# Transformer trunk with S5 state-space layer, latent attention and convolutional FFNs

A Trainium2 kernel in Tile, and a series of changes to it. Each change is traced through the code, then its result is given.

`s5` splits the 256 tokens into 32 chunks of 8 steps and handles 16 pairs of groups (`NG = 2`) in 18 trips, software-pipelined through the `part_*` functions. `part_k` builds the filter `K` of a pair of groups on TensorE, sends it through a DRAM tile `kd`, and reads it back as shifted windows `TP`. `part_v`, `part_r` and `part_h` carry the state across chunks by a scan in a rotating frame, and `part_c` adds the product of `U` with `TP` to the state term and evacuates it to `yg`. `part_d` applies Gelu, transposes `yg` and splits it into high and low parts for the GLU; attention and two FFNs follow. Tile assigns the slots and places every semaphore from the accesses to each tile.

## The inputs

The reference program's inputs, by name, type and shape:

~~~text
x: float32 [1, 256, 2048]
positions: int32 [1, 256]
norm_g: float32 [2, 4, 2048]
ssm_a_re: float32 [1, 128, 64]
ssm_a_im: float32 [1, 128, 64]
ssm_log_dt: float32 [1, 128]
ssm_b_re: float32 [1, 128, 64, 16]
ssm_b_im: float32 [1, 128, 64, 16]
ssm_c_re: float32 [1, 128, 16, 64]
ssm_c_im: float32 [1, 128, 16, 64]
ssm_d: float32 [1, 128, 16]
ssm_w_glu: float32 [1, 2048, 4096]
ssm_b_glu: float32 [1, 4096]
kv_norm_g: float32 [2048]
w_dkv: float32 [2048, 576]
ckv_norm_g: float32 [512]
w_ukv: float32 [512, 4096]
w_dq: float32 [1, 2048, 512]
cq_norm_g: float32 [1, 512]
w_uq: float32 [1, 512, 3072]
w_o: float32 [1, 2048, 2048]
ffn_w_gate: float32 [2, 2048, 5632]
ffn_w_up: float32 [2, 2048, 5632]
ffn_conv_w: float32 [2, 3, 5632]
ffn_conv_b: float32 [2, 5632]
ffn_w_down: float32 [2, 5632, 2048]
~~~

## The kernel

This version passes the check below. Parts that the changes do not touch are left out, as marked.

~~~python
import math
from contextlib import ExitStack, nullcontext
import concourse.bass as bass
import concourse.tile as tile
from concourse import mybir
from concourse._compat import with_exitstack
F32 = mybir.dt.float32
F32R = mybir.dt.float32r
I32 = mybir.dt.int32
AF = mybir.ActivationFunctionType
ALU = mybir.AluOpType
AX = mybir.AxisListType
P = 128
D = 2048
S = 256
NB = S // P
KT = D // P
NCH = D // 512
DFF = 5632
FT = DFF // P
HEADS = 16
RANK = 512
EPS = 1e-6
SCALE = 192.0 ** -0.5
MAGIC = 12582912.0
INV2PI = 1.0 / (2.0 * math.pi)
TWO_PI = 6.283185
PI_LO = 3.1415925
C1 = 6.28125
C2 = 0.0019350051879882812
C3 = 2.0 * math.pi - C1 - C2
PARTS = (6, 6, 6, 2, 2)
HOLD6 = ((0, 2), (4, 6), (10, 12), (14, 16), (8, None), (None, None))
LATE = ((1, 1), (2, 1), (3, 1), (1, 0), (2, 0), (3, 0))
HOLD = ((0, 2), (4, 6), (8, None), (None, None))
C_ID, C_PS, C_PR, C_BO, C_DM, C_MK, C_CV = 0, 128, 256, 384, 512, 528, 592
C_SG, C_NSG, C_TPI, C_FR, C_RS, C_HP, C_MH, C_END = 624, 625, 626, 627, 628, 629, 630, 638
@with_exitstack
def tile_trunk(ctx: ExitStack, tc: tile.TileContext, a: dict):
    nc = tc.nc
    act, dve, pool, pe, sync = nc.scalar, nc.vector, nc.gpsimd, nc.tensor, nc.sync
    cnt = [0]
    def T(pl, shape, dt=F32, tag=None, bufs=None):
        cnt[0] += 1
        kw = {"bufs": bufs} if bufs else {}
        return pl.tile(shape, dt, tag=tag, name=f"{tag}_{cnt[0]}", **kw)
    cp = ctx.enter_context(tc.tile_pool(name="cp", bufs=1))
    aa = ctx.enter_context(tc.tile_pool(name="aa", bufs=1))
    env = {"wp": ctx.enter_context(tc.tile_pool(name="wp", bufs=2)), "wb": 3}
    sp = ctx.enter_context(tc.tile_pool(name="sp", bufs=6))
    fp = ctx.enter_context(tc.tile_pool(name="fp", bufs=2))
    ps = ctx.enter_context(tc.tile_pool(name="ps", bufs=4, space=bass.MemoryType.PSUM))
    def wk():
        return T(ps, [P, 512], F32, "wk")
    def accb():
        return T(ps, [P, 512], F32, "acc")
    cst = T(cp, [P, C_END], F32, "cst")
    ident = cst[:, C_ID : C_ID + P]
    eps_half = cst[:, C_MH : C_MH + 8]
    def split(hi, lo, src, eng=None):
        act.activation(hi, src, AF.Copy)
        (eng or dve).tensor_tensor(lo, src, hi.bitcast(F32), op=ALU.subtract)
    def wunit(src, nk, cols, gain=None, heads=False, slots=(None, None), onpool=()):
        wp, nb = env["wp"], env["wb"]
        raw = T(wp, [P, nk, cols], F32, "raw")
        sync.dma_start(raw, src)
        out = []
        hk = max(nk // 2, 1)
        for i, h in enumerate(range(0, nk, hk)):
# ... lines 70 to 81 left out
            elif gain is None:
                split(hi, lo, raw[:, h : h + hk, :], pool if slots[i] in onpool else None)
            else:
                for k in range(hk):
                    g = gain[:, h + k : h + k + 1]
                    act.activation(hi[:, k, :], raw[:, h + k, :], AF.Copy, scale=g)
                    dve.scalar_tensor_tensor(
                        lo[:, k, :], raw[:, h + k, :], g, hi[:, k, :].bitcast(F32), op0=ALU.mult, op1=ALU.subtract
# ... lines 90 to 92 left out
    def mm3(o, lh, ll, rh, rl, first, last):
        pe.matmul(o, lh, rh, start=first, stop=False)
        pe.matmul(o, lh, rl, start=False, stop=False)
        pe.matmul(o, ll, rh, start=False, stop=last)
    def rstd(tot, width, n):
        ms = T(sp, [P, width], F32, "rs_ms")
        dve.tensor_scalar(ms, tot, 1.0 / n, EPS, op0=ALU.mult, op1=ALU.add)
        y = T(sp, [P, width], F32, "rs_y")
        pool.tensor_tensor(y, ms, eps_half[:, :width], op=ALU.pow)
        t = T(sp, [P, width], F32, "rs_t")
        dve.tensor_tensor(t, y, y, op=ALU.mult)
        dve.tensor_tensor(t, t, ms, op=ALU.mult)
        dve.tensor_scalar(t, t, -0.5, 1.5, op0=ALU.mult, op1=ALU.add)
        r = T(sp, [P, width], F32, "rs_r")
        dve.tensor_tensor(r, t, y, op=ALU.mult)
        return r
    def gain_tile(src):
        return T(env["ap"], [P, D], F32, "gb", 1), src
    def gain_load(g):
        sync.dma_start(g[0], g[1].partition_broadcast(P))
    def sq_acc(src, stat):
        w = src.shape[-1]
        junk = T(aa, [P, 512], mybir.dt.bfloat16, "junk", 1)
        act.activation(junk[:, :w], src, AF.Square, accum_out=stat)
    def rstd1(stat, n):
        w = stat.shape[-1] - 1
        pool.memset(stat[:, w : w + 1], EPS * n)
        t = T(sp, [P, 1], F32, "tot")
        dve.tensor_reduce(t, stat, axis=AX.X, op=ALU.add)
        y = T(sp, [P, 1], F32, "rs_y1")
        pool.tensor_tensor(y, t, eps_half[:, 0:1], op=ALU.pow)
        m = T(sp, [P, 1], F32, "rs_m1")
        dve.tensor_scalar(m, t, -0.5 * math.sqrt(n), None, op0=ALU.mult)
# ... lines 126 to 130 left out
    def transposed(src, hi, lo):
        pt = accb()
        ptv = pt.rearrange("p (k t) -> p k t", t=P)
        for k in range(4):
            pe.transpose(ptv[:, k, :], src[:, k * P : (k + 1) * P], ident)
        split(hi, lo, ptv)
    def finish_chunk(f, fst, tb, n, g):
        c = f[tb][:, n * 512 : (n + 1) * 512]
        sq_acc(c, fst[tb][:, n : n + 1])
        with behind(env["turn"] if tb else None):
            dve.tensor_tensor(c, c, g[0][:, n * 512 : (n + 1) * 512], op=ALU.mult)
    def post_norm(f, fst, tb, x, xst):
        r = rstd1(fst[tb], D)
        for n in range(NCH):
            c = slice(n * 512, (n + 1) * 512)
            dve.scalar_tensor_tensor(x[tb][:, c], f[tb][:, c], r, x[tb][:, c], op0=ALU.mult, op1=ALU.add)
            if xst is None:
                sync.dma_start(a["out"][tb * P : (tb + 1) * P, c], x[tb][:, c])
                continue
            sq_acc(x[tb][:, c], xst[:, n : n + 1])
    def pre_scale(xst):
        d = T(env["ap"], [P, 512], F32, "xh", 2)[:, :P]
        ins = dve.tensor_scalar(d, ident, rstd1(xst, D), None, op0=ALU.mult)
        return d, ins.ins
    def behind(ins):
        return nullcontext() if ins is None else tc.issue_after(ins)
    def pre_turn(h, d, tb, g):
        for n in range(NCH):
# ... lines 159 to 167 left out
            for k in range(4):
                gk = g[:, 4 * n + k : 4 * n + k + 1]
                act.activation(hi[:, k, :], ptv[:, k, :], AF.Copy, scale=gk)
                dve.scalar_tensor_tensor(
                    lo[:, k, :], ptv[:, k, :], gk, hi[:, k, :].bitcast(F32), op0=ALU.mult, op1=ALU.subtract
                )
    def stats(w=NCH):
        return T(sp, [P, w + 1], F32, f"st{w}")
    A = []
    def act_tiles():
        A.append(T(aa, [P, 4, 2, S], F32R, f"act{len(A)}"))
    def acts4(tb, q, ks):
        ts_ = slice(tb * P, (tb + 1) * P)
        return A[q][:, ks, 0, ts_], A[q][:, ks, 1, ts_]
    def acts(tb, kt):
        return acts4(tb, kt // 4, kt % 4)
    def pair(kt):
        return A[kt // 4][:, kt % 4]
    def f_pair():
        return [T(fp, [P, D], F32, "f") for _ in range(NB)]
    half_pi = cst[:, C_HP : C_HP + 1]
    def reduced(r, ang, n):
        dve.tensor_scalar(n, ang, INV2PI, MAGIC, op0=ALU.mult, op1=ALU.add)
        dve.tensor_scalar(n, n, MAGIC, None, op0=ALU.subtract)
        dve.scalar_tensor_tensor(r, n, -C1, ang, op0=ALU.mult, op1=ALU.add)
        dve.scalar_tensor_tensor(r, n, -C2, r, op0=ALU.mult, op1=ALU.add)
        dve.scalar_tensor_tensor(r, n, -C3, r, op0=ALU.mult, op1=ALU.add)
        dve.tensor_scalar(r, r, PI_LO, -PI_LO, op0=ALU.min, op1=ALU.max)
    def sincos(si, co, r, n, scale=1.0):
        dve.scalar_tensor_tensor(n, r, -1.0, r, op0=ALU.mult, op1=ALU.max)
        act.activation(si, r, AF.Sin, scale=scale)
        act.activation(co, n, AF.Sin, bias=half_pi, scale=-1.0)
    glu_w = a["w_glu"].rearrange("(j b p) n -> b p j n", j=4, p=P)
    def glu_load(n, b, half, slots=(None, None)):
        col = half * D + n * 512
        return wunit(glu_w[b][:, :, col : col + 512], 4, 512, slots=slots)
    def glu_mm(bank, b, tb, halves):
        hk, u = halves
        for i, (wh, wl) in enumerate(u):
            for k in range(hk):
                j = i * hk + k
                mm3(bank, *acts(tb, 4 * b + j), wh[:, k, :], wl[:, k, :], b == 0 and j == 0, b == 3 and j == 3)
    def glu_early(f, n, b, half):
        hv = glu_load(n, b, half)
        banks = [accb(), accb()]
        for tb in range(NB):
            hk, u = hv
            for i, (wh, wl) in enumerate(u):
                for k in range(hk):
                    j = i * hk + k
                    mm3(banks[tb], *acts(tb, 4 * b + j), wh[:, k, :], wl[:, k, :], j == 0, j == 3)
        glu_keep(f, n, b, half, banks)
    def glu_keep(f, n, b, half, banks):
        o = half * 1024 + n * 512
        for tb in range(NB):
            c = f[tb][:, o : o + 512]
            if b == 0:
                act.activation(c, banks[tb], AF.Copy)
            else:
                dve.tensor_tensor(c, banks[tb], c, op=ALU.add)
    def s5(f):
        with tc.tile_pool(name="s5", bufs=2) as q1, tc.tile_pool(name="dr", bufs=2, space=bass.MemoryType.DRAM) as dr:
            w0 = env["wp"]
            dt = T(q1, [P, P], F32, "dt", 1)
            sA = T(q1, [P, 2, P], F32, "sA", 1)
            sync.dma_start(sA, a["sA"])
            sync.dma_start(dt, a["sL"].partition_broadcast(P))
            sync.dma_start(cst, a["cst"])
            X = [T(w0, [P, 4, 512], F32, "raw") for _ in range(2)]
            for k in range(8):
                sync.dma_start(X[k // 4][:, k % 4, :], a["xs"][k])
            gX = T(q1, [P, 512], F32, "gX", 1)
            dB = T(q1, [P, 512], F32, "dB", 1)
            sync.dma_start(gX, a["gX"])
            sync.dma_start(dB, a["dX"])
            for z, v in ((gkv, a["gkv"]), (gq, a["gq"]), (gf[0], a["gf"][0]), (gf[1], a["gf"][1])):
                sync.dma_start(z, v)
            def t1(tag, w=1):
                return T(q1, [P, w, P], F32, tag, 1)
            def flat(z):
                return z.rearrange("p w n -> p (w n)")
            act.activation(dt, dt, AF.Exp)
            bz = t1("e2", 2)
            dve.tensor_tensor(bz, sA, dt.unsqueeze(1).to_broadcast([P, 2, P]), op=ALU.mult)
            ar, phi = bz[:, 0, :], bz[:, 1, :]
            mag, mag8 = flat(t1("mag")), flat(t1("mag8"))
            act.activation(mag, ar, AF.Exp)
            act.activation(mag8, ar, AF.Exp, scale=8.0)
            xst = T(sp, [P, 8], F32, "xst8", 1)
            for k in range(8):
                sq_acc(X[k // 4][:, k % 4, :], xst[:, k : k + 1])
            r, nn = T(q1, [P, P], F32, "R"), T(q1, [P, P], F32, "w2")
            reduced(r, phi, nn)
            L = {k: t1(f"L{k}", 2) for k in (1, 2, 4, 8)}
            sincos(L[1][:, 1, :], L[1][:, 0, :], r, nn)
            dve.tensor_tensor(L[1], L[1], mag.unsqueeze(1).to_broadcast([P, 2, P]), op=ALU.mult)
            den, pr, qr = T(q1, [P, P], F32, "w1"), t1("pu", 2), t1("pw", 2)
            dve.tensor_tensor(pr, sA, sA, op=ALU.mult)
            dve.tensor_tensor(den, pr[:, 0, :], pr[:, 1, :], op=ALU.add)
            dve.reciprocal(den, den)
            dve.tensor_scalar(nn, L[1][:, 0, :], -1.0, None, op0=ALU.add)
            dve.tensor_tensor(pr, sA, nn.unsqueeze(1).to_broadcast([P, 2, P]), op=ALU.mult)
            dve.tensor_tensor(qr, sA, L[1][:, 1:2, :].to_broadcast([P, 2, P]), op=ALU.mult)
            cf = t1("cf", 2)
            dve.tensor_tensor(cf[:, 0, :], pr[:, 0, :], qr[:, 1, :], op=ALU.add)
            dve.tensor_tensor(cf[:, 1, :], qr[:, 0, :], pr[:, 1, :], op=ALU.subtract)
            dve.tensor_tensor(cf, cf, den.unsqueeze(1).to_broadcast([P, 2, P]), op=ALU.mult)
            for k in (1, 2, 4):
                u = t1("uu", 2)
                dve.tensor_tensor(u, L[k], L[k], op=ALU.mult)
                dve.scalar_tensor_tensor(
                    L[2 * k][:, 1, :], L[k][:, 0, :], 2.0, L[k][:, 1, :], op0=ALU.mult, op1=ALU.mult
                )
                dve.tensor_tensor(L[2 * k][:, 0, :], u[:, 0, :], u[:, 1, :], op=ALU.subtract)
            th, tn = flat(t1("th")), T(q1, [P, P], F32, "w1")
            dve.tensor_scalar(th, r, 8.0 * INV2PI, None, op0=ALU.mult)
            dve.tensor_scalar(tn, th, MAGIC, MAGIC, op0=ALU.add, op1=ALU.subtract)
            dve.tensor_tensor(th, th, tn, op=ALU.subtract)
            Ks = [T(q1, [P, 240 * 2], F32, f"K{i}", 1) for i in range(2)]
            for K in Ks:
                pool.memset(K[:, 2 * P :], 0.0)
            Ds = [T(q1, [P, 8, 32], F32, f"dc{i}", 1) for i in range(2)]
            Hs = [T(q1, [P, 8, 32], F32, f"H{i}", 1) for i in range(2)]
            for z in Ds + Hs:
                pool.memset(z[:, :, 0:1], 0.0)
            dmask = cst[:, C_DM : C_DM + 16]
            dve.tensor_tensor(
                dB.rearrange("p (g q) -> p g q", q=16),
                dB.rearrange("p (g q) -> p g q", q=16),
                dmask.unsqueeze(1).to_broadcast([P, 32, 16]),
                op=ALU.mult,
            )
            def first_norm():
                pst = wk()
                pe.matmul(pst[:, :8], cst[:, C_BO : C_BO + P], xst, start=True, stop=True)
                return rstd(pst[:, :8], 8, D)
            Xn = [T(aa, [P, 8, P], F32, f"act{q}") for q in range(4)]
            def scale_x(rs, qt):
                c = slice(P * qt, P * qt + P)
                for h in range(2):
                    dve.tensor_tensor(
                        X[h][:, :, c], X[h][:, :, c], gX[:, c].unsqueeze(1).to_broadcast([P, 4, P]), op=ALU.mult
                    )
                for s in range(8):
                    act.activation(
                        Xn[qt][:, :, 16 * s : 16 * s + 16],
                        X[s // 4][:, s % 4, c].rearrange("p (g q) -> p g q", q=16),
                        AF.Copy,
                        scale=rs[:, s : s + 1],
                    )
            def powers(qt):
                ps_ = slice(32 * qt, 32 * qt + 32)
                z = T(q1, [P, 2, 9, 2, 32], F32, "z")
                pool.memset(z[:, 0, 8, 1, :], 1.0)
                pool.memset(z[:, 1, 8, 1, :], 0.0)
                act.activation(z[:, :, 8, 0, :], cf[:, :, ps_], AF.Copy)
                act.activation(z[:, :, 0, 1, :], L[8][:, :, ps_], AF.Copy)
                for k, o, i, m in ((1, 7, 8, 1), (2, 5, 7, 2), (4, 1, 5, 4)):
                    def v(b):
                        return z[:, :, b : b + m].rearrange("p c m t n -> p c (m t) n")
                    def l(c):
                        return L[k][:, c, ps_].unsqueeze(1).unsqueeze(1).to_broadcast([P, 2, 2 * m, 32])
                    u, w = (T(q1, [P, 2, 8, 32], F32, n, 1)[:, :, : 2 * m, :] for n in ("pu", "pw"))
                    dve.tensor_tensor(u, v(i), l(0), op=ALU.mult)
# ... lines 332 to 334 left out
                zs = T(q1, [P, 4, 8, 32], F32, "zs")
                act.activation(zs[:, 1], z[:, 1, 0:8, 1, :], AF.Copy, scale=cst[:, C_SG : C_SG + 1])
                act.activation(zs[:, 2], z[:, 0, 1:9, 0, :], AF.Copy, scale=cst[:, C_NSG : C_NSG + 1])
                act.activation(zs[:, 3], z[:, 1, 1:9, 0, :], AF.Copy, scale=-1.0)
                act.activation(zs[:, 0], z[:, 0, 0:8, 1, :], AF.Copy)
                return zs
            def frames(k):
                ps_ = slice(FR * NP * k, FR * NP * (k + 1))
                m, n = T(q1, [P, FR * NP, 32], F32, "si"), T(q1, [P, FR * NP, 32], F32, "co")
                cv = cst[:, C_CV : C_CV + 32].unsqueeze(1).to_broadcast([P, FR * NP, 32])
                dve.tensor_tensor(m, th[:, ps_].unsqueeze(2).to_broadcast([P, FR * NP, 32]), cv, op=ALU.mult)
                dve.tensor_scalar(n, m, MAGIC, MAGIC, op0=ALU.add, op1=ALU.subtract)
                dve.tensor_tensor(m, m, n, op=ALU.subtract)
                act.activation(n, m, AF.Abs)
                act.activation(m, m, AF.Sin, scale=cst[:, C_TPI : C_TPI + 1])
                act.activation(n, n, AF.Sin, bias=half_pi, scale=-TWO_PI)
                return [z.rearrange("p (k n) c -> k p (n c)", k=FR) for z in (m, n)]
            FR = 2
            NG = 2
            NP = 4 * NG
            PB = 32 // NP
            W = 32 * NP
            def tiled(*terms, diag=None):
                o = wk()[:, : NG * P]
                for g in range(NG):
                    for i, (lhs, rhs) in enumerate(terms):
                        for j in range(4):
                            pe.matmul(
                                o[32 * j : 32 * j + 32, g * P : (g + 1) * P], lhs(g, j), rhs(g, j),
                                start=g == 0 and i == 0, stop=diag is None and g == NG - 1 and i == len(terms) - 1,
                                tile_position=(0, 32 * j),
                            )
                if diag is not None:
                    for j in range(4):
                        pe.matmul(
                            by_group(o)[32 * j : 32 * j + 32, :, 112:128], ident[:, 32 * j : 32 * j + 32], diag,
                            start=False, stop=True, tile_position=(0, 32 * j),
                        )
                return o
            def by_group(z):
                return z.rearrange("p (g t) -> p g t", g=NG)
            def flat2(z):
                return z.rearrange("p s q -> p (s q)")
            def part_a(sb, z):
                h = (sb % PB) * NP
                bc4 = T(q1, [P, 4, NP, 16], F32, "bc")
                sync.dma_start(bc4, a["sBC"][sb])
                def zt(i):
                    return z[:, i, :, h : h + NP].rearrange("p i n -> p n i").unsqueeze(3).to_broadcast([P, NP, 8, 16])
                def bc(k):
                    return bc4[:, k].unsqueeze(2).to_broadcast([P, NP, 8, 16])
                e1, e2, f1, f2 = (T(q1, [P, NP, 8, 16], F32, t, b) for t, b in (("e1", 2), ("e2", 1), ("f1", 3), ("f2", 3)))
                dve.tensor_tensor(f1, zt(2), bc(2), op=ALU.mult)
                dve.tensor_tensor(f2, zt(3), bc(3), op=ALU.mult)
                dve.tensor_tensor(e1, zt(0), bc(0), op=ALU.mult)
                dve.tensor_tensor(e2, zt(1), bc(1), op=ALU.mult)
                dve.tensor_tensor(e1, e1, e2, op=ALU.add)
                return e1, (f1, f2), bc4
            def part_k(sb, ff, bc4):
                puv = wk()[:, : NG * P].rearrange("p (g t) -> p g t", g=NG)
                for g in range(NG):
                    gi = NG * sb % 8 + g
                    pe.transpose(puv[:, g, :], Xn[sb // PB][:, gi, :], ident)
                U = T(q1, [P, NG, P], F32, "U", 3)
                act.activation(U, puv, AF.Copy)
                bw = bc4.rearrange("p k n q -> p (k n q)")
                def b1(g, j):
                    return bw[:, 16 * (4 * g + j) : 16 * (4 * g + j) + 32]
                skip = dB.rearrange("p (g q) -> p g q", q=16)[:, NG * sb : NG * (sb + 1), :]
                pkg = by_group(
                    tiled(*((b1, lambda g, j, z=z: flat2(z[:, 4 * g + j])) for z in ff), diag=skip)
                )
                K = Ks[sb % 2]
                act.activation(K[:, : NG * P].rearrange("p (c g) -> p g c", g=NG), pkg, AF.Copy)
                kd = T(dr, [P, 240 * NG], F32, "kd", 3)
                sync.dma_start(kd, K)
                TP = T(q1, [P, 4, P * NG], F32, "TP")
                for j in range(4):
                    rows = kd[32 * j : 32 * j + 16, :]
                    sync.dma_start(
                        TP[:, j, :],
                        bass.AP(rows.tensor, rows.offset, [[16 * NG, 8], [240 * NG, 16], [1, P * NG]]),
                    )
                return U, TP
            def part_e(e1):
                ET = T(q1, [P, NP, P], F32, "ET", 1)
                for w in range(NG):
                    ptv = wk().rearrange("p (g t) -> p g t", g=4)
                    for g in range(4):
                        pe.transpose(ptv[:, g, :], e1[:, 4 * w + g].rearrange("p s q -> p (s q)"), ident)
                    act.activation(ET[:, 4 * w : 4 * w + 4, :], ptv, AF.Copy)
                return ET
            def part_v(U, ET):
                pvg = by_group(tiled((lambda g, j: U[:, g, 32 * j : 32 * j + 32], lambda g, j: ET[:, 4 * g + j, :])))
                vs = T(q1, [P, NG, 192], F32, "vs", 1)
                act.activation(vs[:, :, 0:P], pvg, AF.Copy)
                act.activation(vs[:, :, P:192], pvg[:, :, 0:64], AF.Copy)
                return vs
            def part_r(sb, vs, si, co):
                pvv = wk()
                pvt, pvs = pvv[:, :W], pvv[:, W : 2 * W]
                for g in range(NG):
                    o = slice(g * P, (g + 1) * P)
                    pe.transpose(pvt[:, o], vs[:, g, 0:P], ident)
# ... lines 439 to 444 left out
                act.activation(
                    dc[:, :, 1:32], mag8[:, NP * sb : NP * sb + NP].unsqueeze(2).to_broadcast([P, NP, 31]), AF.Copy
                )
                R = T(q1, [P, W], F32, "R")
                dve.tensor_tensor_scan(R, dc.rearrange("p n c -> p (n c)"), w1, 0.0, op0=ALU.mult, op1=ALU.add)
                return R
            def part_h(sb, R, si, co):
                prs = wk()[:, :W]
                pe.matmul(prs, cst[:, C_PS : C_PS + P], R, start=True, stop=True)
                h1, h2 = T(q1, [P, W], F32, "w1"), T(q1, [P, W], F32, "w2")
                dve.tensor_tensor(h1, R, co, op=ALU.mult)
                dve.tensor_tensor(h2, prs, si, op=ALU.mult)
                H = Hs[sb % 2]
                def cc(w):
                    return w.rearrange("p (n c) -> p n c", c=32)[:, :, 0:31]
                dve.tensor_tensor(H[:, :, 1:32], cc(h1), cc(h2), op=ALU.subtract)
                return H
            def part_c(sb, yg, ff, U, TP, H):
                def h(g, j):
                    return H[:, 4 * g + j, :]
                py = tiled(
                    (lambda g, j: U[:, g, 32 * j : 32 * j + 32], lambda g, j: TP[:, j, :].rearrange("p (c g) -> p g c", g=NG)[:, g, :]),
                    *((h, lambda g, j, z=z: flat2(z[:, 4 * g + j])) for z in ff),
                )
                o = (sb % PB) * 16 * NG
                act.activation(
                    yg[:, :, o : o + 16 * NG].rearrange("p t (g q) -> p g t q", q=16),
                    py.rearrange("p (g t q) -> p g t q", g=NG, q=16),
                    AF.Copy,
                )
            def glu_steps(b):
                for n in range(2):
                    for half in range(2):
                        yield glu_early(f, n, b, half)
            def part_d(qt, yg):
                act_tiles()
                act.activation(yg, yg, AF.Gelu_apprx_tanh)
                for hh in range(2):
                    ptv = wk().rearrange("p (t m) -> p t m", t=4)
                    for t in range(4):
                        pe.transpose(ptv[:, t, :], yg[:, 7 - (4 * hh + t), :], ident)
                    def av(z):
                        return z.rearrange("p j (c t) -> p t j c", t=8)[:, 4 * hh : 4 * hh + 4]
                    for tb in range(NB):
                        hi, lo = acts4(tb, qt, slice(0, 4))
                        src = ptv.rearrange("p t (j c) -> p t j c", j=4)[:, :, :, 16 * tb : 16 * tb + 16]
                        split(av(hi), av(lo), src)
            todo, ab, fr, U, TP, ET, H = [], {}, {}, {}, {}, {}, {}
            nb = 4 * PB
            def lead(n):
                if n >= nb:
                    return
                if n % PB == 0:
                    z[0] = powers(n // PB)
                ab[n] = part_a(n, z[0])
                if n % FR == 0:
                    si, co = frames(n // FR)
                    for k in range(FR):
                        fr[n + k] = (si[k], co[k])
# ... lines 504 to 507 left out
            for n in range(nb + 2):
                if 0 <= n - 1 < nb:
                    vs = part_v(U[n - 1], ET.pop(n - 1))
                if n >= 2:
                    m = n - 2
                    if m % PB == 0:
                        yg = T(q1, [P, 8, P], F32, "yg", 1)
                    part_c(m, yg, ab.pop(m)[1], U.pop(m), TP.pop(m), H.pop(m))
                if 0 <= n - 1 < nb:
                    R = part_r(n - 1, vs, *fr[n - 1])
                if n < nb:
                    U[n], TP[n] = part_k(n, *ab[n][1:])
                    ET[n] = part_e(ab[n][0])
                if 0 <= n - 1 < nb:
                    H[n - 1] = part_h(n - 1, R, *fr.pop(n - 1))
                if n >= 2 and m % PB == PB - 1:
                    part_d(m // PB, yg)
                    todo.append(glu_steps(m // PB))
                lead(n + 1)
# ... lines 527 to 534 left out
    krE, krO = T(cp, [P, S], F32, "krE"), T(cp, [P, S], F32, "krO")
    pool.memset(krE, 0.0)
    pool.memset(krO, 0.0)
    masks = cst[:, C_MK : C_MK + 64]
    def load_x(x):
        for tb in range(NB):
            sync.dma_start(x[tb], a["x"][tb * P : (tb + 1) * P, :])
    def rope_tables(q1):
        posI = T(q1, [P, S], I32, "pos", 1)
        sync.dma_start(posI, a["pos"][0].partition_broadcast(P))
        ang, rr, rn = (T(q1, [P, S], F32, n, 1) for n in ("ra", "rb", "rc"))
        dve.tensor_copy(ang, posI)
        dve.tensor_scalar(ang, ang, cst[:, C_FR : C_FR + 1], None, op0=ALU.mult)
        reduced(rr, ang, rn)
        sincos(rsin, rcos, rr, rn, cst[:, C_RS : C_RS + 1])
    def glu_rest(q1, todo, f, fst, gain, done):
        def finish(n, tb, banks, bb):
            c = f[tb][:, n * 512 : (n + 1) * 512]
            val, gate = (c, f[tb][:, 1024 + n * 512 : 1536 + n * 512]) if n < 2 else (banks[tb], banks[2 + tb])
            sg = T(q1, [P, 512], F32, "sg", 2)
            dve.tensor_tensor(sg, gate, bb[:, 1, :], op=ALU.add)
            act.activation(sg, sg, AF.Sigmoid)
            dve.tensor_tensor(c, val, bb[:, 0, :], op=ALU.add)
            dve.tensor_tensor(c, c, sg, op=ALU.mult)
            finish_chunk(f, fst, tb, n, gain)
        def bias(n):
            bb = T(q1, [P, 2, 512], F32, "bias", 2)
            for h in range(2):
                sync.dma_start(bb[:, h, :], a["b_glu"][0, h * D + n * 512 : h * D + (n + 1) * 512].partition_broadcast(P))
            return bb
        env["yp"] = q1
# ... lines 566 to 596 left out
        for tb in range(NB):
# ... lines 598 to 603 left out
            done(tb, 0)
        return lambda: done(1, 1)
    def ffn(l, tail, before, gain, f, fst, done):
        with tc.tile_pool(name=f"ff{l}", bufs=2) as q1:
# ... lines 608 to 610 left out
            cw = T(q1, [P, 3, FT], F32, "cw", 1)
            sync.dma_start(cw, a["conv_w"][l])
            cb = T(q1, [P, FT], F32, "cb", 1)
            sync.dma_start(cb, a["conv_b"][l])
            def swapped(bank, which, kh, halves, tb):
                hk, u = halves
                o = bank[:, which * S : (which + 1) * S]
                for i, (wh, wl) in enumerate(u):
                    for k in range(hk):
                        kt = 8 * kh + i * hk + k
                        mm3(o, *acts(tb, kt), wh[:, k, :], wl[:, k, :], kt == 0, kt == KT - 1)
# ... lines 622 to 634 left out
            def summed(two, tag):
                z = T(q1, [P, 2, S], F32, tag)
                for ft in range(2):
                    act.activation(z[:, ft, :], two[ft][:, S:], AF.Copy)
                    dve.tensor_tensor(z[:, ft, :], two[ft][:, :S], z[:, ft, :], op=ALU.add)
                return z
            def outer(bank, hid, un, halves, tb):
                hk, u = halves
                for i, (wh, wl) in enumerate(u):
                    for k in range(hk):
                        kk = 4 * un + i * hk + k
                        hh, hl = hid[kk // 2]
                        ts_ = slice(tb * P, (tb + 1) * P)
                        mm3(bank, hh[:, kk % 2, ts_], hl[:, kk % 2, ts_], wh[:, k, :], wl[:, k, :], kk == 0, kk == 2 * len(hid) - 1)
# ... lines 649 to 699 left out
                def load(n, un, slots=(None, None)):
                    k0 = 2 * p0 + 4 * un
                    return wunit(wd[:, k0 : k0 + 4, n * 512 : (n + 1) * 512], 4, 512, slots=slots)
                def evac(n, tb, bank):
                    c = f[tb][:, n * 512 : (n + 1) * 512]
                    if part == 0:
                        act.activation(c, bank, AF.Copy)
                    else:
                        dve.tensor_tensor(c, bank, c, op=ALU.add)
                    if last:
                        finish_chunk(f, fst, tb, n, gain)
# ... lines 711 to 733 left out
    def attention(tail, before, gpost, f, fst, done):
        with tc.tile_pool(name="at", bufs=2) as q1:
# ... lines 736 to 752 left out
                def turn():
                    for tb in range(NB):
                        ts_ = slice(tb * P, (tb + 1) * P)
                        transposed(cn[tb], c[:, :, 0, ts_], c[:, :, 1, ts_])
                    return c
                return turn
            def down(bank, un, tb, halves):
                hk, u = halves
                for i, (wh, wl) in enumerate(u):
                    for k in range(hk):
                        kt = 4 * un + i * hk + k
                        mm3(bank, *acts(tb, kt), wh[:, k, :], wl[:, k, :], kt == 0, kt == KT - 1)
# ... lines 765 to 813 left out
            def keys(hp):
# ... lines 815 to 829 left out
                knT, v = T(q1, [P, 2, S], F32, "knT"), T(q1, [P, NB, 256], F32, "v")
                act.activation(knT, bkv, AF.Copy)
                dve.tensor_copy(v, bvv)
                return knT, v
            def queries(hp):
# ... lines 835 to 844 left out
                qnT = T(q1, [P, 2, S], F32, "qnT")
                act.activation(qnT, bqv, AF.Copy)
                s = T(q1, [P, S], F32, "rpx")
                act.activation(s, br[:, :S], AF.Copy)
                return qnT, s, br
            def scores(hp, knT, qnT, qr):
                out = []
                prs = prs_[:, hp % 2]
                for b in range(NB):
# ... lines 854 to 860 left out
                    dve.tensor_tensor(
                        scv[:, :, nk - 64 :], scv[:, :, nk - 64 :], masks.unsqueeze(1).to_broadcast([P, 2, 64]), op=ALU.add
                    )
                    mx, sm = T(sp, [P, 2], F32, "mx"), T(sp, [P, 2], F32, "sm")
# ... lines 865 to 876 left out
            def values(hp, v, sc):
# ... lines 878 to 880 left out
                for h in range(2):
                    pe.transpose(t0[:, h, :], p0[:, h, :P], ident)
                act.activation(pT[:, :, 0:P], t0, AF.Copy)
                t1 = accb()
                for h in range(2):
                    for kb in range(2):
                        o = h * 256 + kb * P
                        pe.transpose(t1[:, o : o + P], p1[:, h, kb * P : (kb + 1) * P], ident)
                act.activation(pT[:, :, P:384], t1.rearrange("p (h t) -> p h t", h=2), AF.Copy)
                po = accb()
                pov = po.rearrange("p (h t) -> p h t", h=2)
# ... lines 892 to 896 left out
            def load(n, un, slots=(None, None)):
                return wunit(wo[:, 4 * un : 4 * un + 4, n * 512 : (n + 1) * 512], 4, 512, slots=slots)
            def project(n, un, banks):
                hv = load(n, un)
                for tb in range(NB):
                    down(banks[tb], un, tb, hv)
            NP = HEADS // 2
# ... lines 904 to 923 left out
            def chunk(n, tb, banks):
                c = f[tb][:, n * 512 : (n + 1) * 512]
                act.activation(c, banks[tb], AF.Copy)
                finish_chunk(f, fst, tb, n, gpost)
            for n in range(NCH):
# ... lines 929 to 940 left out
                for tb in range(NB if n == NCH - 2 else 0, NB):
# ... lines 942 to 948 left out
                    if held:
                        done(tb, 0)
        return lambda: done(1, 1)
    def rope(q1, s, sw):
        pe.matmul(sw, cst[:, C_PR : C_PR + P], s, start=True, stop=True)
        o, t = T(q1, [P, S], F32, "rpo"), T(q1, [P, S], F32, "rpt")
        dve.tensor_tensor(o, s, rcos, op=ALU.mult)
        dve.tensor_tensor(t, sw, rsin, op=ALU.mult)
        dve.tensor_tensor(o, o, t, op=ALU.add)
        return o
# ... lines 959 to 961 left out
    env["ap"] = ctx.enter_context(tc.tile_pool(name="ap", bufs=1))
    env["xp"] = ctx.enter_context(tc.tile_pool(name="xp", bufs=1))
# ... lines 964 to 969 left out
        def done(tb, stage):
            if stage == 0:
                post_norm(f, fst, tb, x, xst[tb])
                if not last:
                    dg[tb], ins = pre_scale(xst[tb])
                    if tb == 0:
                        env["turn"] = ins
            elif not last:
                pre_turn(x[tb], dg[tb], tb, gpre)
        return gp, f, fst, done
    with tc.tile_pool(name="gl", bufs=2) as q1:
        gs, f, fst, done = begin(ng[0, 1], gf[0], f=f)
        tail = glu_rest(q1, todo, f, fst, gs, done)
        rope_tables(q1)
    tail = ffn(0, tail, env["turn"], *begin(ng[0, 3], None))
    tail = attention(tail, env["turn"], *begin(ng[1, 1], gf[1]))
    ffn(1, tail, env["turn"], *begin(ng[1, 3], None, True))
def _constants():
    import numpy as np
    c = np.zeros((P, C_END), np.float32)
    p = np.arange(P)
    c[p, C_ID + p] = 1.0
    c[p, C_PS + (p + 64) % P] = 1.0
    c[p, C_PR + (p ^ 32)] = 1.0
    c[:, C_BO : C_BO + P] = (p[:, None] % 32) == (p[None, :] % 32)
    c[:, C_DM : C_DM + 16] = (p[:, None] % 32) == np.arange(16)[None, :]
    c[:64, C_MK : C_MK + 64] = -1e30
    c[:, C_CV : C_CV + 32] = np.arange(32)
    sg = np.where(p < 64, -1.0, 1.0)
    c[:, C_SG] = sg
    c[:, C_NSG] = -sg
    c[:, C_TPI] = -sg * TWO_PI
    fr = np.float32(10000.0) ** (-np.arange(0, 64, 2, dtype=np.float32) / np.float32(64))
    c[:, C_FR] = fr[p % 32]
    c[:, C_RS] = np.where(p % 64 < 32, -1.0, 1.0)
    c[:, C_HP] = math.pi / 2
    c[:, C_MH : C_MH + 8] = -0.5
    return c
def _arrays(i):
    import numpy as np
    g = lambda n: np.asarray(i[n])
    def per_state(u):
        v = u.reshape(4, 32, 64).transpose(2, 1, 0).reshape(64, P)
        return np.concatenate([v, v], 0)
    def blocks(re, im):
        t = lambda v: v.reshape(4, 16, 2, 64, 16).transpose(1, 3, 2, 0, 4).reshape(16, 64, 8, 16)
        re, im = t(re), t(im)
        return [np.concatenate([re, im], 1), np.concatenate([im, re], 1)]
    pn = lambda v: v.reshape(KT, P).T
    arrays = {
        "cst": _constants(),
        "x": g("x")[0],
        "xs": g("x")[0].reshape(32, 8, 4, 512).transpose(1, 2, 0, 3).reshape(8, P, 512),
        "pos": g("positions"),
        "norm_g": g("norm_g"),
        "sA": np.stack([per_state(g("ssm_a_re")[0]), per_state(g("ssm_a_im")[0])], 1),
        "sL": g("ssm_log_dt")[0].reshape(4, 32).T.reshape(P),
        "sBC": np.stack(
            blocks(g("ssm_b_re")[0], g("ssm_b_im")[0])
            + blocks(g("ssm_c_re")[0].transpose(0, 2, 1), g("ssm_c_im")[0].transpose(0, 2, 1)),
            2,
        ),
        "gX": np.repeat(g("norm_g")[0, 0].reshape(4, 512), 32, 0),
        "dX": np.repeat(g("ssm_d")[0].reshape(4, 512), 32, 0),
        "w_glu": g("ssm_w_glu")[0],
        "b_glu": g("ssm_b_glu"),
        "gf": np.stack([pn(g("norm_g")[l, 2]) for l in range(2)]),
        "gkv": pn(g("kv_norm_g")),
        "gq": pn(g("norm_g")[1, 0]),
# ... lines 1039 to 1050 left out
    }
    return {k: np.ascontiguousarray(v) for k, v in arrays.items()}
def kernel(**inputs):
    import concourse.bacc as bacc
# ... lines 1055 to 1057 left out
    for name, v in _arrays(inputs).items():
        arrays[f"in_{name}"] = v
        aps[name] = nc.dram_tensor(f"in_{name}", v.shape, mybir.dt.from_np(v.dtype), kind="ExternalInput").ap()
    aps["out"] = nc.dram_tensor("out_0", (S, D), F32, kind="ExternalOutput").ap()
# ... lines 1062 to 1066 left out
~~~

## The check

Each version is built for the chip and then run in the instruction-level simulator with its race detector on. The run must end, and the outputs must be finite and agree with the reference within bounds. A version can fail by a data race (a PSUM bank conflict among them), a semaphore race, a deadlock, NaN or inf, wrong values, a read of memory that it has not written, or a refusal by the build. The simulator fills memory that was never written with NaN and refuses most reads of bytes that still belong to an earlier tile. Tile gives a tile its slot at its first write; tiles of one tag take their slots in the order in which the code first writes them, while other ready work may be reordered; a deadlock over slots is found when the kernel is built.

## Change 1, to the kernel above

~~~diff
--- before.py
+++ after.py
@@ -283,9 +283,9 @@
             dve.tensor_scalar(th, r, 8.0 * INV2PI, None, op0=ALU.mult)
             dve.tensor_scalar(tn, th, MAGIC, MAGIC, op0=ALU.add, op1=ALU.subtract)
             dve.tensor_tensor(th, th, tn, op=ALU.subtract)
-            Ks = [T(q1, [P, 240 * 2], F32, f"K{i}", 1) for i in range(2)]
+            Ks = [T(q1, [P, 2, 240], F32, f"K{i}", 1) for i in range(2)]
             for K in Ks:
-                pool.memset(K[:, 2 * P :], 0.0)
+                pool.memset(K[:, :, P:], 0.0)
             Ds = [T(q1, [P, 8, 32], F32, f"dc{i}", 1) for i in range(2)]
             Hs = [T(q1, [P, 8, 32], F32, f"H{i}", 1) for i in range(2)]
             for z in Ds + Hs:
@@ -405,15 +405,14 @@
                     tiled(*((b1, lambda g, j, z=z: flat2(z[:, 4 * g + j])) for z in ff), diag=skip)
                 )
                 K = Ks[sb % 2]
-                act.activation(K[:, : NG * P].rearrange("p (c g) -> p g c", g=NG), pkg, AF.Copy)
-                kd = T(dr, [P, 240 * NG], F32, "kd", 3)
-                sync.dma_start(kd, K)
-                TP = T(q1, [P, 4, P * NG], F32, "TP")
+                act.activation(K[:, :, :P], pkg, AF.Copy)
+                kd = T(dr, [16, 4 * NG, 240], F32, "kd")
                 for j in range(4):
-                    rows = kd[32 * j : 32 * j + 16, :]
+                    sync.dma_start(kd[:, NG * j : NG * j + NG, :], K[32 * j : 32 * j + 16])
+                TP = T(q1, [P, 4, NG * P], F32, "TP")
+                for s in range(8):
                     sync.dma_start(
-                        TP[:, j, :],
-                        bass.AP(rows.tensor, rows.offset, [[16 * NG, 8], [240 * NG, 16], [1, P * NG]]),
+                        TP[16 * s : 16 * s + 16].rearrange("p j (g c) -> p (j g) c", g=NG), kd[:, :, 16 * s : 16 * s + P]
                     )
                 return U, TP
             def part_e(e1):
~~~

The change stores `K`, `kd` and `TP` group by group, and fills `TP` with eight window DMAs from a `kd` written by four. Two things are to be checked: whether the eight windows of `kd` read only kernel values and the zeros set in `K[:, :, P:]`, and whether the view of `TP` in `part_c` follows the order in which the DMAs write it.

`act.activation(K[:, :, :P], pkg, AF.Copy)` writes columns 0 to 127 of both groups, and `pool.memset(K[:, :, P:], 0.0)` sets columns 128 to 239. Four DMAs copy rows 32j to 32j + 15 of `K` into `kd`, two of its eight middle entries each, so all of `kd` is written. Window s covers columns 16s to 16s + 127, and the last one, s = 7, ends at 239. Every window holds only kernel values and zeros.

The DMAs write through `"p j (g c) -> p (j g) c"`, so column c of group g lands at offset 128g + c of `TP[:, j, :]`. `part_c` still takes `TP[:, j, :].rearrange("p (c g) -> p g c", g=NG)[:, g, :]`, which fetches offset 2c + g. The two agree only at g = 0, c = 0 and at g = 1, c = 127.

For g = 0, position 1 receives column 2, and position 64 receives offset 128, which is column 0 of group 1. The product with `U` mixes lags and groups, and `py` carries wrong sums into `yg` and the output.

Verdict: it gives wrong values.

Result: the version gave wrong values.

~~~text
output 0 (1, 256, 2048): relative error 1.155e+00 (under 2e-2 is asked for); farthest at (0, 251, 248): 4.141963481903076 for -8.815549850463867
~~~

## Change 2, to the kernel above

~~~diff
--- before.py
+++ after.py
@@ -283,9 +283,9 @@
             dve.tensor_scalar(th, r, 8.0 * INV2PI, None, op0=ALU.mult)
             dve.tensor_scalar(tn, th, MAGIC, MAGIC, op0=ALU.add, op1=ALU.subtract)
             dve.tensor_tensor(th, th, tn, op=ALU.subtract)
-            Ks = [T(q1, [P, 240 * 2], F32, f"K{i}", 1) for i in range(2)]
+            Ks = [T(q1, [P, 2, 240], F32, f"K{i}", 1) for i in range(2)]
             for K in Ks:
-                pool.memset(K[:, 2 * P :], 0.0)
+                pool.memset(K[:, :, P:], 0.0)
             Ds = [T(q1, [P, 8, 32], F32, f"dc{i}", 1) for i in range(2)]
             Hs = [T(q1, [P, 8, 32], F32, f"H{i}", 1) for i in range(2)]
             for z in Ds + Hs:
@@ -405,15 +405,14 @@
                     tiled(*((b1, lambda g, j, z=z: flat2(z[:, 4 * g + j])) for z in ff), diag=skip)
                 )
                 K = Ks[sb % 2]
-                act.activation(K[:, : NG * P].rearrange("p (c g) -> p g c", g=NG), pkg, AF.Copy)
-                kd = T(dr, [P, 240 * NG], F32, "kd", 3)
-                sync.dma_start(kd, K)
-                TP = T(q1, [P, 4, P * NG], F32, "TP")
+                act.activation(K[:, :, :P], pkg, AF.Copy)
+                kd = T(dr, [16, 4 * NG, 240], F32, "kd")
                 for j in range(4):
-                    rows = kd[32 * j : 32 * j + 16, :]
+                    sync.dma_start(kd[:, NG * j : NG * j + NG, :], K[32 * j : 32 * j + 16])
+                TP = T(q1, [P, 4, NG * P], F32, "TP")
+                for s in range(8):
                     sync.dma_start(
-                        TP[:, j, :],
-                        bass.AP(rows.tensor, rows.offset, [[16 * NG, 8], [240 * NG, 16], [1, P * NG]]),
+                        TP[16 * s : 16 * s + 16].rearrange("p j (g c) -> p (j g) c", g=NG), kd[:, :, 16 * s : 16 * s + P]
                     )
                 return U, TP
             def part_e(e1):
@@ -463,7 +462,7 @@
                 def h(g, j):
                     return H[:, 4 * g + j, :]
                 py = tiled(
-                    (lambda g, j: U[:, g, 32 * j : 32 * j + 32], lambda g, j: TP[:, j, :].rearrange("p (c g) -> p g c", g=NG)[:, g, :]),
+                    (lambda g, j: U[:, g, 32 * j : 32 * j + 32], lambda g, j: TP[:, j, g * P : (g + 1) * P]),
                     *((h, lambda g, j, z=z: flat2(z[:, 4 * g + j])) for z in ff),
                 )
                 o = (sb % PB) * 16 * NG
~~~

The change stores `K`, `kd` and `TP` group by group, fills `TP` with eight window DMAs, and has `part_c` read `TP` by contiguous group slices. Two things are to be checked: whether `TP[:, j, g * P : (g + 1) * P]` holds the shifted rows of group `g` that `part_c` needs, and whether each `kd` tile is fully written before its windows read it.

Four DMAs put `K[32j + q, g, c]` at `kd[q, 2j + g, c]`, and window s puts `kd[q, 2j + g, 16s + c]` into row 16s + q of `TP` at offset 128g + c of block j. `part_c` reads offsets 128g to 128g + 127 of that block. It gets row q of group g shifted by 16s columns, with c in order; columns from 128 to 239 are the zeros of the memset.

`kd` has 16 tiles in the DRAM pool `dr`, one for each call of `part_k`. Each has twelve accesses: four writes and eight reads. Each window spans all eight middle entries and so waits for all four writes. The Trainium skill's page "DMA: Bandwidth & Descriptors" says that only the completion semaphore orders two such DMAs; Tile places that wait.

The windows of sb need the `TP` slot that `part_c` of sb - 2 frees, and trip n = sb issues that call before `part_k`. No wait closes a circle.

Verdict: it passes the check.

Result: the version passed the check.

## Change 3, on top of change 2

~~~diff
--- before.py
+++ after.py
@@ -34,7 +34,7 @@
 LATE = ((1, 1), (2, 1), (3, 1), (1, 0), (2, 0), (3, 0))
 HOLD = ((0, 2), (4, 6), (8, None), (None, None))
 C_ID, C_PS, C_PR, C_BO, C_DM, C_MK, C_CV = 0, 128, 256, 384, 512, 528, 592
-C_SG, C_NSG, C_TPI, C_FR, C_RS, C_HP, C_MH, C_END = 624, 625, 626, 627, 628, 629, 630, 638
+C_SG, C_NSG, C_TPI, C_FR, C_RS, C_HP, C_MH, C_SL, C_END = 624, 625, 626, 627, 628, 629, 630, 638, 766
 @with_exitstack
 def tile_trunk(ctx: ExitStack, tc: tile.TileContext, a: dict):
     nc = tc.nc
@@ -236,7 +236,7 @@
             X = [T(w0, [P, 4, 512], F32, "raw") for _ in range(2)]
             for k in range(8):
                 sync.dma_start(X[k // 4][:, k % 4, :], a["xs"][k])
-            gX = T(q1, [P, 512], F32, "gX", 1)
+            gX = T(q1, [P, 512], F32, "yg", 1)
             dB = T(q1, [P, 512], F32, "dB", 1)
             sync.dma_start(gX, a["gX"])
             sync.dma_start(dB, a["dX"])
~~~

The change widens `cst` by 128 columns under the name `C_SL` and gives `gX` the tag `yg`, whose single slot it then shares with `yg`. Two things are to be checked: whether the last read of `gX` in `scale_x` comes before the first write of `yg`, and whether the wider `cst` agrees with the array from `_constants` and leaves the existing columns in place.

`gX` is first written by `sync.dma_start(gX, a["gX"])`; `yg` is first written by the activation that ends `part_c` for m = 0, in trip n = 2. The tag has one slot, sized to the larger tile's 4096 bytes per partition. That activation waits for the release of `gX`, and the release waits for every accessor: in the printed lines the DMA and the multiplications in `scale_x`, two per `qt`. Those multiplications touch only `X` and `gX` and need nothing made from `yg`, so all reads end before the slot changes hands and no circle forms. Four `part_c` calls, with o = 0, 32, 64 and 96, then fill all 128 columns of `yg` before `part_d` reads it.

`_constants` allocates `np.zeros((P, C_END), np.float32)`, the DRAM tensor takes its shape from that array, and the tile is `[P, C_END]`: 766 columns in all three, filled by one DMA. Offsets up to `C_MH` = 630 are unchanged, and its eight columns end where `C_SL` = 638 begins. The new columns hold zeros that no printed line reads.

Verdict: it passes the check.

Result: the version passed the check.

## Change 4, on top of change 2

~~~diff
--- before.py
+++ after.py
@@ -34,7 +34,7 @@
 LATE = ((1, 1), (2, 1), (3, 1), (1, 0), (2, 0), (3, 0))
 HOLD = ((0, 2), (4, 6), (8, None), (None, None))
 C_ID, C_PS, C_PR, C_BO, C_DM, C_MK, C_CV = 0, 128, 256, 384, 512, 528, 592
-C_SG, C_NSG, C_TPI, C_FR, C_RS, C_HP, C_MH, C_END = 624, 625, 626, 627, 628, 629, 630, 638
+C_SG, C_NSG, C_TPI, C_FR, C_RS, C_HP, C_MH, C_TPB, C_END = 624, 625, 626, 627, 628, 629, 630, 638, 639
 @with_exitstack
 def tile_trunk(ctx: ExitStack, tc: tile.TileContext, a: dict):
     nc = tc.nc
@@ -993,11 +993,12 @@
     c[:, C_BO : C_BO + P] = (p[:, None] % 32) == (p[None, :] % 32)
     c[:, C_DM : C_DM + 16] = (p[:, None] % 32) == np.arange(16)[None, :]
     c[:64, C_MK : C_MK + 64] = -1e30
-    c[:, C_CV : C_CV + 32] = np.arange(32)
+    c[:, C_CV : C_CV + 32] = np.arange(32) - 16
     sg = np.where(p < 64, -1.0, 1.0)
     c[:, C_SG] = sg
     c[:, C_NSG] = -sg
     c[:, C_TPI] = -sg * TWO_PI
+    c[:, C_TPB] = sg * TWO_PI / 2
     fr = np.float32(10000.0) ** (-np.arange(0, 64, 2, dtype=np.float32) / np.float32(64))
     c[:, C_FR] = fr[p % 32]
     c[:, C_RS] = np.where(p % 64 < 32, -1.0, 1.0)
~~~

The change shifts the frame indices in the `C_CV` columns by -16 and adds one constant column, `C_TPB`. Two things are to be checked: whether the phase offset that `frames` puts into `si` and `co` cancels between `part_r` and `part_h`, and whether `frames` reduces the products of `th` with negative indices to the range that its `AF.Sin` calls need.

`cv` is read in `frames`, where column n now gets the phase th[n] * (c - 16), an offset of -16 th[n] for every c. `fr` hands the same `si` and `co` to `part_r` and `part_h`. Between them `tensor_tensor_scan` multiplies by the real `mag8`, which `per_state` makes equal on partitions p and p + 64. `part_h` turns `R` forward by the frame angle. The kernel passes with indices 0 to 31, and `part_r` has no other angle input, so it must turn its input back by that angle. The offset therefore turns every scan input by one constant, which commutes with a real decay, and `part_h` undoes it.

`th` less its rounded value lies within 0.5 of zero, so the products lie within 8. `MAGIC` is 1.5 * 2^23, and adding either sign stays between 2^23 and 2^24, where fp32 spacing is 1; `n` is the nearest integer. `m` ends within 0.5, the sine argument within 3.1415925, and the cosine's within half of pi. No printed line reads `C_TPB`.

Verdict: it passes the check.

Result: the version passed the check.

## Change 5, on top of change 2

~~~diff
--- before.py
+++ after.py
@@ -406,9 +406,9 @@
                 )
                 K = Ks[sb % 2]
                 act.activation(K[:, :, :P], pkg, AF.Copy)
-                kd = T(dr, [16, 4 * NG, 240], F32, "kd")
+                kd = T(dr, [16, 4 * NG, 240], F32, "kd", 2)
                 for j in range(4):
-                    sync.dma_start(kd[:, NG * j : NG * j + NG, :], K[32 * j : 32 * j + 16])
+                    sync.dma_start(kd[:, NG * j : NG * j + NG, :], K[32 * j + 16 : 32 * j + 32])
                 TP = T(q1, [P, 4, NG * P], F32, "TP")
                 for s in range(8):
                     sync.dma_start(
@@ -463,13 +463,13 @@
                     return H[:, 4 * g + j, :]
                 py = tiled(
                     (lambda g, j: U[:, g, 32 * j : 32 * j + 32], lambda g, j: TP[:, j, g * P : (g + 1) * P]),
-                    *((h, lambda g, j, z=z: flat2(z[:, 4 * g + j])) for z in ff),
+                    *((h, lambda g, j, z=z: flat2(z[:, 4 * g + j, 0:8, :])) for z in ff),
                 )
                 o = (sb % PB) * 16 * NG
                 act.activation(
                     yg[:, :, o : o + 16 * NG].rearrange("p t (g q) -> p g t q", q=16),
                     py.rearrange("p (g t q) -> p g t q", g=NG, q=16),
-                    AF.Copy,
+                    AF.Gelu_apprx_tanh,
                 )
             def glu_steps(b):
                 for n in range(2):
~~~

The change copies rows `32 * j + 16 : 32 * j + 32` of `K` into `kd`, states its two buffers, slices `z` explicitly, and evacuates `py` with `AF.Gelu_apprx_tanh`. Two things are to be checked: whether those rows of `K` hold the kernel and skip values of the group that `part_c` multiplies, and whether `yg` receives the Gelu exactly once by the transposes in `part_d`.

`b1` takes 32 columns of `bw` from `16 * (4 * g + j)`. The first 16 are the input matrix of block 4g + j; the next 16 belong to block 4g + j + 1, or to k = 1 when 4g + j is 7. Rows 32j + 16 to 32j + 31 of `K` thus combine a neighbour's columns with the filters of block 4g + j. The `diag` matmul adds rows of `dB` that `dmask` has zeroed, since `p % 32` is at least 16 there, so these rows lack the skip term too. They are written, hence finite, but `part_c` multiplies their `TP` with the `U` of block 4g + j, and `py` is wrong.

The slice `0:8` of `z` is its whole axis, and 2 buffers are the default of `dr`. The evacuation of `py` applies Gelu while writing `yg`, yet `part_d` keeps `act.activation(yg, yg, AF.Gelu_apprx_tanh)`, so the transposes read a Gelu of a Gelu. This is a second fault. The rows come first, because `TP` is filled before `py` is formed; both reach the output.

Verdict: it gives wrong values.

Result: the version gave wrong values.

~~~text
output 0 (1, 256, 2048): relative error 1.186e+00 (under 2e-2 is asked for); farthest at (0, 100, 1425): -4.982792377471924 for 7.944480895996094
~~~
